# A change to a kernel

A Trainium2 kernel in raw Bass. Each change is traced through the code before it is run; then its result is given, and at the end why.

## The inputs

From the reference program:

~~~python
D_MODEL = 1024
BATCH = 1
SEQ = 512
DEPTH = 1
GRID_W = 64
CTX_LEN = 256
GLA_HEADS = 4
GLA_DK = 64
GLA_DV = 128
GLA_KEY = GLA_HEADS * GLA_DK
GLA_VAL = GLA_HEADS * GLA_DV
GLA_RANK = 16
GLA_CHUNK = 64
GATE_NORMALIZER = 16.0
POOL_WINDOWS = (2, 4, 8, 16)
POOL_GROUPS = 4
POOL_CH = 128
POOL_WIDTH = POOL_GROUPS * POOL_CH
N_BRANCHES = 2
N_EXPERTS = 16
D_EXPERT = 1024
EC_CAPACITY = 2
EPS = 1e-6
CTX_COLS = (GLA_KEY, GLA_VAL, GLA_RANK, GLA_RANK)
N_CTX_COLS = GLA_KEY + GLA_VAL + 2 * GLA_RANK
ALL_COLS = (N_CTX_COLS, GLA_KEY, GLA_VAL, POOL_WIDTH, N_BRANCHES * D_MODEL)
D_IN = N_CTX_COLS + GLA_KEY + GLA_VAL + POOL_WIDTH + N_BRANCHES * D_MODEL
DEPTH_2 = 2
HEAD_DIM = 64
ROPE_THETA = 10000.0
NORM_EPS = 1e-6
QUERY_BLOCK = 128
N_MEM = 256
SWA_HEADS = 8
SWA_KV_HEADS = 2
SWA_WINDOW = 128
NSA_HEADS = 8
NSA_KV_GROUPS = 2
NSA_CMP_BLOCK = 32
NSA_CMP_STRIDE = 16
NSA_SEL_BLOCK = 64
NSA_N_SEL = 16
NSA_WINDOW = 512
NSA_FORCE_BONUS = 1e4
MLA_HEADS = 8
N_BRANCH = 3
def setup_inputs(seed=0):
    out = dict(first_inputs(seed))
    for name, value in second_inputs(seed + 1).items():
        if name != "x":
            out[name + "_2"] = value
    return out
def setup_inputs(seed=0):
    import zlib
    import numpy as np
    out = dict(_drawn_inputs(seed))
    spreads = {}
    factors = {'ctx': 2.72,
     'c_ctx': 3.761,
     'norm1_g': 6.382,
     'norm2_g': 7.023,
     'b_decay': 6.935,
     'gla_norm_g': 8.0,
     'swa_sinks_2': 5.187,
     'nsa_pe_k_2': 8.0,
     'nsa_pe_v_2': 2.712,
     'mla_q_norm_2': 4.65,
     'mla_kv_norm_2': 2.802,
     'norm_xattn_2': 3.425}
    for name, (base, spread) in spreads.items():
        noise = np.random.default_rng([zlib.crc32(name.encode()), seed]).standard_normal(out[name].shape)
        drawn = base * np.exp(spread * noise) if base else spread * noise
        out[name] = jnp.asarray(drawn.astype(out[name].dtype))
    for name, factor in factors.items():
        out[name] = (out[name] * factor).astype(out[name].dtype)
    return out
~~~

## The kernel

This version passes the check below. Parts that the changes do not touch are left out, as marked.

~~~python
from contextlib import ExitStack
import concourse.bass as bass
from concourse import mybir
import numpy as np
F32 = mybir.dt.float32
I32 = mybir.dt.int32
U32 = mybir.dt.uint32
ALU = mybir.AluOpType
ACT = mybir.ActivationFunctionType
AX = mybir.AxisListType
P = 128
T, D, CTX, MEM = 512, 1024, 256, 256
KD, TT = D // P, T // P
# ... lines 14 to 16 left out
E, CAP, FE = 16, 2 * T // 16, 1024
LAYERS = 2
HEADS, HD = 8, 64
NCMP = (T - 32) // 16 + 1
# ... lines 21 to 34 left out
SLOTS = SLOTS_ONE + E * SLOTS_EXPERT + LAYERS * SLOTS_LAYER
def numbered(stages):
    first, n = {}, 0
    for name, count in stages:
        first[name] = n
# ... lines 40 to 48 stand in the diff
    ("kcvc", 2), ("b_fm", 12), ("cmp", 4), ("ot1", 4), ("merge1", 16),
    ("kr", 2), ("lat", 5), ("rms_q", 1), ("rms_kv", 1), ("q_fm", 16), ("k_fm", 8), ("v_mla", 4),
    ("ot2", 4), ("merge2", 16), ("out", 8),
    ("rms_x", 1), ("rms_m", 1), ("xq", 4), ("xk", 4), ("xv", 2), ("ot3", 4), ("xo", 8),
    ("rms_f", 1), ("gu", 2 * NFF), ("down", 8)])
BANKS = 3
BANK0 = 5
# ... lines 56 to 77 left out
def constants():
    c = np.zeros((P, N_CST), np.float32)
    r = np.arange(P)
    def put(arr, at, name, v):
        o, w = at[name]
        arr[:, o:o + w] = v
# ... lines 84 to 124 left out
def two_blocks(nc, stream, xT_d, ctxT_d, memT_d, pos_d, cst_d, cs1_d, cse_d, inv_d, pr1_d, pr2_d, out_d):
    ctx = ExitStack()
    with ctx:
        def sb(name, shape, dt=F32):
            return ctx.enter_context(nc.sbuf_tensor(name, shape, dt))
        def sem(name):
            return ctx.enter_context(nc.semaphore(name))
# ... lines 132 to 136 left out
        sq = sb("sq", [P, 2, T])
        rstd = sb("rstd", [P, 2, T])
        sig = sb("sig", [P, 2, T])
# ... lines 140 to 146 stand in the diff
            a = arena[:, where[0]:where[0] + n]
            where[0] += n
            assert where[0] <= ARENA, where[0]
            return a.rearrange(dims, **sizes) if dims else a
        pr1 = carve(N_PR1)
        mods = carve(96, "p (n c) -> p n c", c=2)
# ... lines 153 to 158 stand in the diff
        kall = kq[:, 0:1536].rearrange("p (m t) -> p m t", m=2)
        qx = kq[:, 1536:2560].rearrange("p (m t) -> p m t", m=2)
# ... lines 161 to 166 left out
        oT = arena[:, where[0] - 3072:where[0] - 1024].rearrange("p (m t) -> p m t", m=4)
        qm = carve(2048, "p (d t) -> p d t", d=4)
        km = carve(2048, "p (d t) -> p d t", d=4)
# ... lines 170 to 175 stand in the diff
        pa = [poolreg[:, 1280 + 1920 * b:1280 + 1920 * (b + 1)] for b in range(2)]
        posi = y[:, 7, :].bitcast(I32)
        yflat = y[:, :, :].rearrange("p k t -> p (k t)")
        inv = yflat[:, 0:2048].rearrange("p (g t) -> p g t", g=4)
        pT = yflat[:, 2048:4096].rearrange("p (g t) -> p g t", g=4)
        kdT = yflat[:, 0:3072].rearrange("p (m d c) -> p m d c", m=6, d=4)
# ... lines 182 to 199 stand in the diff
        pr2 = carve(N_PR2)
        Q = carve(4096, "p (m t) -> p m t", m=8)
        K = carve(4096, "p (m t) -> p m t", m=8)
        V = carve(2048)
        vtok = V[:, 0:TT * 408].rearrange("p (m n) -> p m n", m=TT)
        vmla = V.rearrange("p (m n) -> p m n", m=TT)
# ... lines 206 to 215 left out
        vcmp = carve(P)
# ... lines 217 to 222 left out
        def c_(name):
            o, w = CST[name]
            return cst[:, o:o + w]
        def p1(name, i=None):
            o, w = PR1[name]
            return pr1[:, o:o + w] if i is None else pr1[:, o + i:o + i + 1]
# ... lines 229 to 231 left out
        def ce_(name):
            o, w = CSE[name]
            return cse[:, o:o + w]
# ... lines 235 to 239 left out
        loaded_pos = sem("loaded_pos")
        loaded_pr2 = sem("loaded_pr2")
# ... lines 242 to 248 stand in the diff
        ctx_made = sem("ctx_made")
        gates_made = sem("gates_made")
# ... lines 251 to 261 left out
        o_squared = sem("o_squared")
        rstd_o = sem("rstd_o")
# ... lines 264 to 272 stand in the diff
        scored, biased, exped, cmp_masked = sem("scored"), sem("biased"), sem("exped"), sem("cmp_masked")
# ... lines 274 to 286 left out
            def bank(self, n):
                return bank[:, BANK0 + n % BANKS, :]
            def wait_made(self, eng, n):
                eng.wait_ge(self.made_sem, self.base + n + 1)
            def wait_taken(self, eng, n):
                eng.wait_ge(self.taken_sem, self.base + n + 1)
        def units():
            out = []
            for qt in range(TT):
                for hh in range(HEADS):
                    g, t = hh // 4, hh % 4
                    r = slice(64 * g, 64 * g + 64)
# ... lines 299 to 305 stand in the diff
                    for hh in range(HEADS):
                        g, t = hh // 4, hh % 4
                        r = slice(64 * g, 64 * g + 64)
                        u = dict(sec=1, qt=qt, h=hh, scale=HD ** -0.5, sink=None, gate=(qt, 3 * hh + branch),
# ... lines 310 to 333 stand in the diff
                u["nb"] = -(-u["nk"] // P)
# ... lines 335 to 343 left out
        def _(sp):
# ... lines 345 to 354 left out
        def _(pe):
            class Weights:
                def __init__(self, slots_before):
                    self.rot0, self.pos, self.seen, self.back = slots_before, 0, 0, 0
                def tile(self, n=1):
                    s = self.pos // SLOT
                    assert (self.pos + n - 1) // SLOT == s
                    if s == self.seen:
                        pe.wait_ge(landed[s % RING], self.rot0 * 16 + 16 * (s // RING + 1))
                        self.seen += 1
                    a = ring[:, s % RING, (self.pos % SLOT) * P:(self.pos % SLOT + n) * P]
                    self.pos += n
                    return a
# ... lines 368 to 371 left out
                def finish(self, tiles, slots):
# ... lines 373 to 379 left out
                    if n:
                        pe.drain().then_inc(slot_read, n)
            W = [None]
            N = [None]
            def mm(out, lhsT, rhs, start, stop, loose=False, hold=False):
                ins = pe.matmul(out, lhsT, rhs, start=start, stop=stop, skip_group_check=loose)
                return ins
            def release():
                n = W[0].pending()
                if n:
                    pe.drain().then_inc(slot_read, n)
            def begin(n):
                if n >= BANKS:
                    N[0].wait_taken(pe, n - BANKS)
                return N[0].bank(n)
# ... lines 395 to 408 left out
            def rms_sum(n, sq0, nk, width=T):
                b = begin(n)
                for k in range(nk):
                    pe.wait_ge(squared, sq0 + k + 1)
                    ins = mm(b[:, 0:width], c_("ones"), sq[:, k % 2, 0:width], k == 0, k == nk - 1)
                    ins.then_inc(summed, 1)
                pe.drain().then_inc(N[0].made_sem, 1)
            W[0] = Weights(0)
# ... lines 417 to 429 stand in the diff
            ch = lambda k: hc[:, k, :]
# ... lines 431 to 433 left out
            def gemm2(n):
                ws = [W[0].tile() for _ in range(KD)]
                for i, (src, w) in enumerate(((xh, T), (ch, CTX))):
# ... lines 437 to 439 left out
                    ins.then_inc(made1, 1)
# ... lines 441 to 451 left out
            for g in range(4):
                b = begin(n1("poolw", g))
                pe.wait_ge(pooled, g + 1)
                mm(b, pr1[:, pwo + P * g:pwo + P * (g + 1)], pT[:, g, :], True, True).then_inc(made1, 1)
            wuo = PR1["wup"][0]
            N[0].wait_taken(pe, n1("r", 1))
            for d in range(4):
                for i, (o, w) in enumerate(((CTX, T), (0, CTX))):
                    b = begin(n1("zk", 4 * d + i))
                    mm(b[:, 0:w], pr1[:, wuo + P * d:wuo + P * (d + 1)], rbuf[:, o:o + w], True, True
                       ).then_inc(made1, 1)
                pe.wait_ge(kd_made, d + 1)
                for i, (a, b_) in enumerate(((0, 4), (4, 6))):
# ... lines 465 to 467 left out
                    ins.then_inc(made1, 1)
            N[0].wait_taken(pe, n1("zk", 15))
            for i in range(11):
                for dr in range(2):
# ... lines 472 to 477 left out
                    ins.then_inc(made1, 1)
# ... lines 479 to 496 left out
            for u in range(17):
                if u < 16:
# ... lines 499 to 505 left out
                    ins.then_inc(made1, 1)
                if u >= 1:
                    intra(u - 1)
            for hh in range(4):
                b = begin(n1("rms_o", hh))
                pe.wait_ge(o_squared, hh + 1)
                mm(b, c_("ones"), osq[:, hh, :], True, True).then_inc(made1, 1)
# ... lines 513 to 527 left out
            for m in range(TT):
                for half in range(2):
# ... lines 530 to 532 left out
                    ins.then_inc(made1, 1)
# ... lines 534 to 539 left out
            ins.then_inc(made1, 1)
            b = begin(n1("affT"))
            pe.wait_ge(aff_made, 1)
            for m in range(TT):
                ins = pe.transpose(b[0:E, P * m:P * m + P], aff[:, 2, m, :], c_("ident"))
            ins.then_inc(made1, 1)
            b = begin(n1("slotT"))
            pe.wait_ge(slot_made, 1)
# ... lines 548 to 585 stand in the diff
                for i, src in enumerate((slot, affT)):
                    b = begin(n1("selw", 2 * p + i))
                    mm(b, cse[0:E, so + P * p:so + P * p + P], src, True, True).then_inc(made1, 1)
            N[0].wait_taken(pe, n1("selw", 15))
            pe.wait_ge(y_taken, E)
            for t in range(8):
                b = begin(n1("scatter", t))
                for p in range(8):
                    ins = mm(b, yexp[:, p, P * t:P * t + P], selw[:, p, :], p == 0, p == 7)
                ins.then_inc(made1, 1)
            rms_sum(n1("rms_f"), 3 * KD, KD)
            with pe.Fori(0, LAYERS) as l:
                W[0] = Weights(l * (SLOTS_LAYER // RING) + (SLOTS_ONE + E * SLOTS_EXPERT) // RING)
# ... lines 599 to 602 left out
                def rope(name, n_tiles, rhs, nk, perm, raw, m=P):
                    for i, (what, j) in enumerate(rope_order(n_tiles)):
                        if what == "raw":
                            gemm(no(name, i), rhs, nk)
                        else:
                            b = begin(no(name, i))
                            N[0].wait_taken(pe, no(name, rope_order(n_tiles).index(("raw", j))))
                            mm(b[0:m, :], c_(perm)[0:m, 0:m], raw(j)[0:m], True, True).then_inc(made2, 1)
                def attend(sec):
                    us = SECTION[sec]
                    first = us[0]["n"]
                    for s in range(len(us) + 3):
                        if s < len(us):
# ... lines 616 to 619 left out
                            mm(bank[:, n % 2, 0:u["nk"]], u["q"], u["k"], True, True).then_inc(scored, 1)
# ... lines 621 to 633 left out
                        if 2 <= s <= len(us) + 1:
                            u = us[s - 2]
                            n = u["n"]
                            pe.wait_ge(turned_out, ub + n + 1)
                            if s - 2 >= 2:
# ... lines 639 to 645 stand in the diff
                            qt = us[s - 3]["qt"]
                            n = no(f"ot{sec}", qt)
                            if qt >= 2:
                                N[0].wait_taken(pe, n - 2)
                            b = bank[:, 6 + qt % 2, :]
                            pe.wait_ge(tok_done, l * 16 + 4 * sec + qt + 1)
# ... lines 652 to 678 left out
                mm(b[:, 0:NCMP], p2("w2k"), cmp1[:, 0, 0:NCMP], True, True).then_inc(made2, 1)
                b = begin(no("cmp", 3))
                mm(b[0:NCMP, 0:P], cmp1[:, 1, 0:NCMP], p2("w2v"), True, True).then_inc(made2, 1)
# ... lines 682 to 687 left out
                mm(b, c_("permM"), lat[:, 5, :], True, True).then_inc(made2, 1)
# ... lines 689 to 727 left out
            for k in range(KD):
                pe.wait_ge(squared, SQ_ONE + LAYERS * SQ_LAYER + k + 1)
                mm(b, c_("ones"), sq[:, k % 2, :], k == 0, k == KD - 1).then_inc(summed, 1)
            pe.drain().then_inc(made1, 1)
        @block.scalar
        def _(act):
# ... lines 734 to 741 left out
            def squares(src, nk, base, width=T, ready=None):
                for k in range(nk):
# ... lines 744 to 748 left out
                    act.activation(sq[:, k % 2, 0:width], src(k), ACT.Square).then_inc(squared, 1)
            def inv_root(N, n, slot_, features, width=T):
                N.wait_made(act, n)
                act.activation(rstd[:, slot_, 0:width], N.bank(n)[:, 0:width], ACT.Ln, bias=c_("eps"),
                               scale=1.0 / features).then_inc(N.taken_sem, 1)
                act.drain()
                act.activation(rstd[:, slot_, 0:width], rstd[:, slot_, 0:width], ACT.Exp, scale=-0.5
# ... lines 756 to 765 stand in the diff
            for g in range(4):
                N.wait_made(act, n1("g", g))
                act.activation(gT[:, g, :], N.bank(n1("g", g)), ACT.Silu).then_inc(taken1, 1)
            for d in range(4):
                act.wait_ge(la_in, d + 1)
                act.activation(las[:, 1, :], las[:, 0, :], ACT.Abs)
                act.drain()
                act.activation(las[:, 1, :], las[:, 1, :], ACT.Exp, scale=-1.0)
                act.drain()
# ... lines 775 to 789 left out
            for hh in range(4):
# ... lines 791 to 794 left out
                act.activation(rstd[:, hh % 2, :], N.bank(n), ACT.Ln, bias=c_("eps"), scale=1.0 / DV
                               ).then_inc(taken1, 1)
                act.drain()
# ... lines 798 to 809 left out
            squares(lambda k: x[:, k, :], KD, 2 * KD, ready=lambda k: N.wait_taken(act, n1("out", k)))
# ... lines 811 to 819 stand in the diff
                act.wait_ge(ang_made, i + 1)
                act.activation(c_t, s_, ACT.Sin, scale=0.5)
                act.activation(s_, s_, ACT.Sin).then_inc(sin_made, 1)
            with act.Fori(0, LAYERS) as l:
# ... lines 824 to 827 left out
                def attend(sec):
                    us = SECTION[sec]
                    for s in range(len(us) + 3):
# ... lines 831 to 842 left out
                        if 1 <= s <= len(us):
# ... lines 844 to 849 left out
                            act.activation(probsT[0:w, n % 2, 0:P * u["nb"]], bank[0:w, 2 + n % 2, 0:P * u["nb"]],
                                           ACT.Copy).then_inc(turned_out, 1)
                        if s >= 3 and us[s - 3]["last"]:
                            qt = us[s - 3]["qt"]
# ... lines 854 to 859 left out
                act.dma_start(pr2, pr2_d[bass.ds(l, 1)].rearrange("a p n -> p (a n)")).then_inc(loaded_pr2, 16)
# ... lines 861 to 863 left out
                act.activation(sgate, vtok[:, :, 384:408], ACT.Sigmoid).then_inc(sgate_made, 1)
# ... lines 865 to 867 left out
                for i in range(2):
# ... lines 869 to 871 left out
                    act.drain().then_inc(cmp_silu, 1)
# ... lines 873 to 898 left out
            act.wait_ge(made1, N_ONE + 1)
            act.activation(rstd[:, 0, :], bank[:, BANK0, :], ACT.Ln, bias=c_("eps"), scale=1.0 / D)
            act.drain()
# ... lines 902 to 904 left out
                act.dma_start(out_d[:, k, :], h[:, k, :]).then_inc(out_sem, 16)
# ... lines 906 to 911 stand in the diff
            for g, w in enumerate(WINDOWS):
                pool.wait_ge(pool_in, g + 1)
                u = pu[g].rearrange("p (r c) -> p r c", r=ROWS)
                src, at, lo = u, 0, 0
                s = 1
                lo, hi = 0, 80
                while s < w:
# ... lines 919 to 922 left out
                    pool.drain()
                    src, at, s = dst, 1 - at, 2 * s
                base = [pa[i].rearrange("p (r c) -> p r c", c=80)[:, :, 0:64] for i in range(2)]
                if at == 1:
                    keep = pa[1][:, 0:640].rearrange("p (r c) -> p r c", r=ROWS)
                    pool.tensor_copy(keep[:, :, 8:72], src[:, :, 8:72])
                    pool.drain()
                    src = keep
                pool.memset(pa[0], 0.0)
                pool.drain()
                pool.tensor_copy(base[0][:, 8:16, :], src[:, :, 8:72])
                pool.drain()
                src, at, s, lo, hi = base[0], 1, 1, 0, 24
                while s < w:
# ... lines 937 to 940 left out
                    pool.drain()
                    src, at, s = dst, 1 - at, 2 * s
                out = pT[:, g, :].rearrange("p (r c) -> p r c", r=ROWS)
                pool.tensor_tensor(out, src[:, 8:16, :], inv[:, g, :].rearrange("p (r c) -> p r c", r=ROWS), ALU.mult)
                pool.drain()
                pool.tensor_tensor(out, out, u[:, :, 8:72], ALU.subtract).then_inc(pooled, 1)
        @block.vector
        def _(dve):
            dr = dve.drain
            N = Numbers(ONE, made1, taken1, 0)
            n1 = N.no
            def take(N, n, out, src=None, m=P, width=512):
                N.wait_made(dve, n)
                dve.tensor_copy(out, N.bank(n)[0:m, 0:width] if src is None else src).then_inc(N.taken_sem, 1)
            def norm(src, dst, gain, slot_, nk, width=T, shift=None, inc=None):
# ... lines 956 to 960 left out
                if shift is not None:
                    dr()
                    for k in range(nk):
                        ins = dve.tensor_scalar(dst(k), dst(k), shift(k), None, ALU.add)
                        if inc is not None:
# ... lines 966 to 975 stand in the diff
                                         op0=ALU.add, op1=ALU.mult)
# ... lines 977 to 984 left out
            for g in range(4):
# ... lines 986 to 988 left out
                dve.tensor_copy(pu[g].rearrange("p (r c) -> p r c", r=ROWS)[:, :, 8:72],
                                N.bank(n1("pool", g)).rearrange("p (r c) -> p r c", r=ROWS)).then_inc(taken1, 1)
# ... lines 991 to 996 left out
            for j in range(2):
                N.wait_made(dve, n1("q", j))
                dve.tensor_scalar(qx[:, j, :], N.bank(n1("q", j)), DKH ** -0.5, None, ALU.mult).then_inc(taken1, 1)
# ... lines 1000 to 1002 left out
            for g in range(4):
                N.wait_made(dve, n1("poolw", g))
                dve.tensor_scalar(mixT[:, g, :], N.bank(n1("poolw", g)), p1("pool_scale", g), None, ALU.mult
                                  ).then_inc(taken1, 1)
            for d in range(4):
                if d >= 1:
                    dve.wait_ge(expo_out, d)
                for i, (o, w) in enumerate(((CTX, T), (0, CTX))):
                    n = n1("zk", 4 * d + i)
                    N.wait_made(dve, n)
                    dve.tensor_scalar(las[:, 0, o:o + w], N.bank(n)[:, 0:w], p1("b_decay", d), None, ALU.add
                                      ).then_inc(taken1, 1)
# ... lines 1015 to 1066 left out
            for u in range(16):
# ... lines 1068 to 1076 left out
                dr().then_inc(taken1, 1)
# ... lines 1078 to 1083 left out
            def merge(N, name, t, i, first, gate_no):
# ... lines 1085 to 1089 left out
                half = sig[:, (i // 2) % 2, :]
                if first:
                    dve.tensor_tensor(y[:, t, :], half, N.bank(n), ALU.mult).then_inc(N.taken_sem, 2)
                else:
                    dve.tensor_tensor(tmp[:, :], half, N.bank(n), ALU.mult)
                    dr()
                    dve.tensor_tensor(y[:, t, :], y[:, t, :], tmp[:, :], ALU.add).then_inc(N.taken_sem, 2)
# ... lines 1097 to 1099 left out
            for t in range(8):
                n = n1("out", t)
                N.wait_made(dve, n)
                dve.scalar_tensor_tensor(out=x[:, t, :], in0=N.bank(n), scalar=mods[:, 16 + t, 0:1], in1=x[:, t, :],
                                         op0=ALU.mult, op1=ALU.add).then_inc(taken1, 1)
# ... lines 1105 to 1115 left out
            dve.tensor_tensor(aff[:, 0, :, :], lg, stat[:, 0, :].rearrange("p (m o) -> p m o", o=1)
                              .to_broadcast([P, TT, E]), ALU.subtract).then_inc(taken1, 1)
# ... lines 1118 to 1123 left out
            dve.tensor_tensor(aff[:, 2, :, :], aff[:, 1, :, :], stat[:, 1, :].rearrange("p (m o) -> p m o", o=1)
                              .to_broadcast([P, TT, E]), ALU.mult).then_inc(aff_made, 1)
            N.wait_made(dve, n1("affT"))
            dve.tensor_copy(work, N.bank(n1("affT"))[0:E, :])
# ... lines 1128 to 1138 left out
            dve.tensor_tensor_scan(slot, work, mark, 0.0, ALU.mult, ALU.add)
            dr()
# ... lines 1141 to 1179 stand in the diff
                dr()
                dve.tensor_scalar(tmp[:, :], N.bank(a), ce_("cidx"), None, ALU.is_equal).then_inc(taken1, 1)
                dr()
                dve.tensor_tensor(selw[:, p, :], tmp[:, :], N.bank(b), ALU.mult).then_inc(taken1, 1)
            for t in range(8):
                n = n1("scatter", t)
                N.wait_made(dve, n)
                dve.scalar_tensor_tensor(out=x[:, t, :], in0=N.bank(n), scalar=mods[:, 40 + t, 0:1], in1=x[:, t, :],
                                         op0=ALU.mult, op1=ALU.add).then_inc(taken1, 1)
# ... lines 1189 to 1217 left out
            with dve.Fori(0, LAYERS) as l:
# ... lines 1219 to 1222 left out
                def rope(name, n_tiles, raw, out, cos_, sin_):
                    order = rope_order(n_tiles)
                    for i, (what, j) in enumerate(order):
# ... lines 1226 to 1232 left out
                        else:
                            dve.tensor_tensor(rope2, N.bank(n), sin_, ALU.mult)
                            dr()
                            dve.tensor_tensor(out(j), rope1[:, j % 2, :], rope2, ALU.add).then_inc(taken2, 1)
                def attend(sec):
                    us = SECTION[sec]
                    for s in range(len(us) + 2):
                        if s < len(us):
                            u = us[s]
                            n, nk, c8 = u["n"], u["nk"], slice(u["n"] % 8, u["n"] % 8 + 1)
# ... lines 1243 to 1245 left out
                                dve.tensor_tensor(S[:, nk - P:nk], S[:, nk - P:nk], c_("causal"), ALU.add)
# ... lines 1247 to 1262 left out
                            if u["kind"] == "cmp":
                                dve.wait_ge(exped, ub + n + 1)
                                dve.scalar_tensor_tensor(out=probs[:, n % 3, 0:nk], in0=probs[:, n % 3, 0:nk], scalar=1.0,
                                                         in1=c_("cmp_mul")[:, o:o + NCMP], op0=ALU.mult, op1=ALU.mult)
                                dr().then_inc(cmp_masked, 1)
                                dve.tensor_reduce(den[:, c8], probs[:, n % 3, 0:nk], AX.X, ALU.add)
# ... lines 1269 to 1275 stand in the diff
                                dve.tensor_tensor(den[:, c8], den[:, c8], esink[:, c8], ALU.add)
                                dr()
                            if u["kind"] == "cmp":
# ... lines 1279 to 1282 left out
                            if u["first"] and u["h"] == 0 and u["qt"] >= 2:
                                N.wait_made(dve, no(f"ot{sec}", u["qt"] - 2))
# ... lines 1285 to 1316 left out
                def blocks(i, name):
                    src = K[:, 2 + i, :]
                    win = bass.AP(tensor=src.tensor, offset=src.offset, ap=[list(src.ap[0]), [1, 32], [16, NCMP]])
                    dve.tensor_tensor(cmpb, win, p2(name).rearrange("p (j o) -> p j o", o=1)
                                      .to_broadcast([P, 32, NCMP]), ALU.add).then_inc(blocks_made, 1)
# ... lines 1322 to 1338 left out
                dve.tensor_tensor(lat[:, 5, :], rope1[:, 0, :], rope2, ALU.add).then_inc(taken2, 1)
# ... lines 1340 to 1355 left out
                def residual(name):
                    for t in range(8):
                        n = no(name, t)
                        N.wait_made(dve, n)
                        dve.tensor_tensor(x[:, t, :], N.bank(n), x[:, t, :], ALU.add).then_inc(taken2, 1)
# ... lines 1361 to 1387 left out
def weight_stream(w):
    stream = np.zeros((SLOTS, P, SLOT * P), np.float32)
    at = [0]
    def put(block, tiles=1):
        s, c = divmod(at[0], SLOT)
        stream[s, 0:block.shape[0], c * P:c * P + block.shape[1]] = block
        at[0] += tiles
    def fm(m, c0, k=KD, width=P):
        for i in range(k):
            put(m[P * i:P * i + P, c0:c0 + width])
    def columns_of(m, parts):
        return np.concatenate([m[:, a:b] for a, b in parts], axis=1)
    def quads(m, k):
        for i in range(k):
            put(m[P * i:P * i + P], 4)
# ... lines 1403 to 1410 stand in the diff
    fm(win, P)
    r = np.zeros((D, P), np.float32)
    r[:, 0:16], r[:, 32:48] = win[:, 768:784], win[:, 784:800]
    fm(r, 0)
# ... lines 1415 to 1419 left out
    for t in range(8):
        fm(win, 2080 + P * t)
        fm(w["w_gla_proj"][0], P * t, 4)
        fm(win, 3104 + P * t)
        fm(w["w_pool_proj"][0], P * t, 4)
    for t in range(8):
# ... lines 1426 to 1438 stand in the diff
        win = w["w_in_2"][l]
        def head_pairs(c0):
            for t in range(4):
                fm(columns_of(win, [(c0 + 64 * t, c0 + 64 * t + 64), (c0 + 64 * t + 256, c0 + 64 * t + 320)]), 0)
# ... lines 1443 to 1466 left out
        for hh in range(HEADS):
            fm(w["mla_w_q_b_2"][l], MLA_D * hh, 3, MLA_D)
        for hh in range(HEADS):
# ... lines 1470 to 1492 left out
def small_weights(w):
    p1 = np.zeros((P, N_PR1), np.float32)
    def put(arr, at, name, v):
        o, n = at[name]
        arr[:, o:o + n] = v
# ... lines 1498 to 1520 left out
def kernel(**inputs):
# ... lines 1522 to 1525 left out
    p1, p2 = small_weights(w)
# ... lines 1527 to 1540 left out
~~~

## The check

Each version is built for the chip and then run in the instruction-level simulator with its race detector on. The run must end, and the outputs must be finite and agree with the reference within bounds. A version can fail by a data race, a semaphore race, a deadlock, NaN or inf, wrong values, a read of memory that it has not written, or a refusal by the build. The simulator fills memory that was never written with NaN and refuses most reads of bytes that still belong to an earlier tile. The race detector takes semaphore waits and drains, with what follows from them, as order. Queue order serves between TensorE's matmuls and transposes, except in the row-tile case below; on another engine it does not order a compute instruction's write after an earlier compute instruction's read, whatever the distance. It also counts as data races, when nothing orders them, two engines on one PSUM bank and 32-partition quadrant, reads included; two matmuls from different row tiles of one tiling mode into one bank and quadrant; and two Pool instructions in which different Q7 cores both read or both write the same 16 partitions, the cores being counted from each operand's start partition. A wait on an engine's compute instruction covers its earlier compute instructions. Most reads of SBUF or PSUM bytes last written under another tensor's name are refused, padding included.

## Change 1, to the kernel above

~~~diff
--- before.py
+++ after.py
@@ -40,9 +40,9 @@
         n += count
     return first, n
 ONE, N_ONE = numbered([
-    ("ada", 1), ("rms_x", 1), ("rms_c", 1), ("pool", 4), ("k", 4), ("r", 2), ("q", 2), ("v", 6), ("g", 4),
+    ("ada", 3), ("adaT", 3), ("rms_x", 1), ("rms_c", 1), ("pool", 4), ("k", 4), ("r", 2), ("q", 2), ("v", 6), ("g", 4),
     ("poolw", 4), ("zk", 16), ("kv", 22), ("s", 16), ("rms_o", 4), ("merge", 32), ("out", 8),
-    ("rms_2", 1), ("h2k", 8), ("logits", 1), ("affT", 1), ("slotT", 1), ("selw", 16), ("scatter", 8),
+    ("rms_2", 1), ("h2k", 8), ("logits", 1), ("affT", 1), ("slotT", 1), ("gather", 16), ("selw", 16), ("scatter", 8),
     ("rms_f", 1)])
 LAY, N_LAY = numbered([
     ("rms_mix", 1), ("a_fm", 10), ("v", 4), ("ot0", 4), ("merge0", 16),
@@ -140,7 +140,7 @@
         tmp = sb("tmp", [P, T])
         y = sb("y", [P, KD, T])
         bank = ctx.enter_context(nc.psum_tensor("bank", [P, 8, 512], F32))
-        ARENA = 28000
+        ARENA = 28096
         arena = sb("arena", [P, ARENA])
         where = [0]
         def carve(n, dims=None, **sizes):
@@ -153,6 +153,7 @@
         amp = carve(24, "p (s n) -> p s n", s=3)
         moe_from = where[0]
         cs1 = carve(N_CS1)
+        c2 = carve(KD * 32, "p (k c) -> p k c", k=KD)
         hc = carve(2048, "p (k t) -> p k t", k=KD)
         qe = hc.rearrange("p k t -> p (k t)").rearrange("p (d t) -> p d t", d=4)
         kq = carve(2560)
@@ -170,6 +171,7 @@
         decay = carve(48, "p (d c) -> p d c", d=4)
         gT = carve(2048, "p (m t) -> p m t", m=4)
         mixT = carve(2048, "p (m t) -> p m t", m=4)
+        adar = arena[:, where[0] - 2048:where[0] - 512].rearrange("p (i n) -> p i n", i=3)
         poolreg = carve(6144)
         SS = poolreg.rearrange("p (d c e) -> p d c e", d=4, c=12)
         pu = [poolreg[:, 640 * (g % 2):640 * (g % 2) + 640] for g in range(4)]
@@ -182,18 +184,19 @@
         where[0] = moe_from
         cse = carve(N_CSE)
         h2k = carve(4096, "p (m n) -> p m n", m=TT)
-        xsT = carve(512, "p (k c) -> p k c", k=8)
-        aT = carve(512, "p (k c) -> p k c", k=8)
-        sg = carve(512)
-        selx = carve(TT * CAP, "p (m c) -> p m c", m=TT)
-        yexp = carve(8 * D, "p (e n) -> p e n", e=8)
-        selw = carve(8 * T, "p (e t) -> p e t", e=8)
+        xs_all = carve(8 * D, "p (e k c) -> p e k c", e=8, k=KD)
+        yexp = xs_all.rearrange("p e k c -> p e (k c)")
+        xsT = carve(D, "p (k c) -> p k c", k=KD)
+        sg = carve(2 * 512, "p (b n) -> p b n", b=2)
+        acts = carve(FE)
+        aT = carve(FE, "p (k c) -> p k c", k=8)
+        selx = carve(TT * E * CAP, "p (m e c) -> p m e c", m=TT, e=E)
+        selw = arena[:, where[0] - 8 * T:where[0]].rearrange("p (e t) -> p e t", e=8)
         rows = carve(4 * T, "p (a t) -> p a t", a=4)
         affT, work, slot, mark = [rows[0:E, i, :] for i in range(4)]
         aff = carve(3 * TT * E, "p (a m e) -> p a m e", a=3, m=TT)
         stat = carve(2 * TT, "p (a m) -> p a m", a=2)
-        slot_tok = carve(TT * 18, "p (m e) -> p m e", m=TT)
-        slot_col = carve(TT)
+        slot_tok = carve(TT * E, "p (m e) -> p m e", m=TT)
         top8 = carve(8)[0:E, :]
         where[0] = 0
         cosT, sinT, cosM, sinM = [carve(T) for _ in range(4)]
@@ -242,7 +245,7 @@
         loaded_mem = sem("loaded_mem")
         made1, taken1 = sem("made1"), sem("taken1")
         made2, taken2 = sem("made2"), sem("taken2")
-        c2_ready = sem("c2_ready")
+        c2_zero, c2_ready = sem("c2_zero"), sem("c2_ready")
         squared, summed = sem("squared"), sem("summed")
         rstd_made = sem("rstd_made")
         h_made = sem("h_made")
@@ -264,9 +267,10 @@
         o_made = sem("o_made")
         affx, affe = sem("affx"), sem("affe")
         aff_made, slot_made = sem("aff_made"), sem("slot_made")
-        sel_ready, xs_made, xs_taken = sem("sel_ready"), sem("xs_made"), sem("xs_taken")
+        sel_ready, xs_taken = sem("sel_ready"), sem("xs_taken")
         gate_made, up_made, silu_made = sem("gate_made"), sem("up_made"), sem("silu_made")
         a_ready, y_made, y_taken = sem("a_ready"), sem("y_made"), sem("y_taken")
+        a_turned, aT_ready = sem("a_turned"), sem("aT_ready")
         x_made = sem("x_made")
         ang_made, sin_made = sem("ang_made"), sem("sin_made")
         layer_done = sem("layer_done")
@@ -299,7 +303,7 @@
                     k0 = max(0, qt - 1)
                     out.append(dict(sec=0, qt=qt, h=hh, q=Q[r, t, P * qt:P * qt + P], k=K[r, 0, P * k0:P * (qt + 1)],
                                     nk=P * (qt + 1 - k0), scale=HD ** -0.5, kind="window",
-                                    v=[vtok[:, j, 64 * g:64 * g + 64] for j in range(k0, qt + 1)], sink=hh,
+                                    v=[vtok[:, j, 0:P] for j in range(k0, qt + 1)], vc=64 * g, sink=hh,
                                     gate=None, first=True, col=64 * hh, last=hh == HEADS - 1))
             for qt in range(TT):
                 for branch in range(3):
@@ -310,24 +314,24 @@
                                  first=branch == 0, col=64 * hh, last=branch == 2 and hh == HEADS - 1)
                         if branch == 0:
                             u.update(q=Q[r, t, P * qt:P * qt + P], k=cmp1[r, 2, 0:NCMP], nk=NCMP, kind="cmp",
-                                     v=[vcmp[0:NCMP, 64 * g:64 * g + 64]])
+                                     v=[vcmp[0:NCMP, :]], vc=64 * g)
                         else:
                             u.update(q=Q[r, 4 + t, P * qt:P * qt + P], k=K[r, branch - 1, 0:P * (qt + 1)],
-                                     nk=P * (qt + 1), kind="causal",
-                                     v=[vtok[:, j, 128 * branch + 64 * g:128 * branch + 64 * g + 64]
-                                        for j in range(qt + 1)])
+                                     nk=P * (qt + 1), kind="causal", vc=64 * g,
+                                     v=[vtok[:, j, P * branch:P * branch + P] for j in range(qt + 1)])
                         out.append(u)
             for qt in range(TT):
                 for hh in range(HEADS):
                     out.append(dict(sec=2, qt=qt, h=hh, q=Q[0:MLA_D, hh, P * qt:P * qt + P],
                                     k=K[0:MLA_D, hh, 0:P * (qt + 1)], nk=P * (qt + 1), scale=MLA_D ** -0.5,
-                                    kind="causal", v=[vmla[:, j, 64 * hh:64 * hh + 64] for j in range(qt + 1)],
+                                    kind="causal", v=[vmla[:, j, P * (hh // 2):P * (hh // 2) + P] for j in range(qt + 1)],
+                                    vc=64 * (hh % 2),
                                     sink=None, gate=None, first=True, col=64 * hh, last=hh == HEADS - 1))
             for qt in range(TT):
                 for hh in range(4):
                     out.append(dict(sec=3, qt=qt, h=hh, q=Q[:, hh, P * qt:P * qt + P], k=K[:, hh, 0:MEM], nk=MEM,
                                     scale=P ** -0.5, kind="full",
-                                    v=[vmla[:, j, P * hh:P * hh + P] for j in range(2)],
+                                    v=[vmla[:, j, P * hh:P * hh + P] for j in range(2)], vc=0,
                                     sink=None, gate=None, first=True, col=P * hh, last=hh == 3))
             for i, u in enumerate(out):
                 u["n"] = i
@@ -417,13 +421,21 @@
             N[0] = Numbers(ONE, made1, taken1, 0)
             n1 = N[0].no
             pe.wait_ge(c2_ready, 1)
-            for t in range(48):
+            for i in range(3):
+                b = begin(n1("ada", i))
                 for k in range(KD):
-                    ins = mm(bank[:, BANK0, 2 * t:2 * t + 2], W[0].tile(), p1("c2")[:, 2 * k:2 * k + 2],
-                             k == 0, k == KD - 1)
-                if t % 2:
-                    release()
-            pe.drain().then_inc(made1, 1)
+                    for j in range(4):
+                        ins = mm(b[32 * j:32 * j + 32, :], c2[:, k, :], W[0].tile(4), k == 0, k == KD - 1)
+                    if k < KD - 1:
+                        release()
+                ins.then_inc(made1, 1)
+                release()
+            for i in range(3):
+                N[0].wait_taken(pe, n1("ada", i))
+                b = begin(n1("adaT", i))
+                for q in range(4):
+                    ins = pe.transpose(b[:, P * q:P * q + P], adar[:, i, P * q:P * q + P], c_("ident"))
+                ins.then_inc(made1, 1)
             rms_sum(n1("rms_x"), 0, KD)
             rms_sum(n1("rms_c"), KD, KD, CTX)
             xh = lambda k: h[:, k, :]
@@ -548,38 +560,43 @@
             for m in range(TT):
                 ins = pe.transpose(b[:, E * m:E * m + E], slot[:, P * m:P * m + P], c_("ident")[0:E, 0:E])
             ins.then_inc(made1, 1)
-            def gather():
-                for k in range(KD):
+            for k in range(KD):
+                for half in range(2):
+                    b = begin(n1("gather", 2 * k + half))
                     for m in range(TT):
-                        ins = mm(bank[:, 0, CAP * k:CAP * k + CAP], h2k[:, m, P * k:P * k + P], selx[:, m, :],
+                        if k == 0 and half == 0:
+                            pe.wait_ge(sel_ready, m + 1)
+                        ins = mm(b, h2k[:, m, P * k:P * k + P],
+                                 selx[:, m, 8 * half:8 * half + 8, :].rearrange("p e c -> p (e c)"),
                                  m == 0, m == TT - 1)
-                ins.then_inc(xs_made, 1)
-            pe.wait_ge(sel_ready, 1)
-            gather()
+                    ins.then_inc(made1, 1)
+            N[0].wait_taken(pe, n1("gather", 15))
             with pe.Fori(0, E // 2) as pair:
                 W[0] = Weights(pair * (2 * SLOTS_EXPERT // RING) + SLOTS_ONE // RING)
-                for j in range(2):
-                    e = pair * 2 + j
-                    pe.wait_ge(xs_taken, e + 1)
-                    for b_no, made in ((1, gate_made), (2, up_made)):
-                        for f in range(8):
-                            for k in range(KD):
-                                ins = mm(bank[:, b_no, CAP * f:CAP * f + CAP], W[0].tile(), xsT[:, k, :],
-                                         k == 0, k == KD - 1)
-                            if f % 2:
-                                release()
-                        pe.drain().then_inc(made, 1)
-                    pe.wait_ge(sel_ready, e + 2)
-                    gather()
-                    pe.wait_ge(a_ready, e + 1)
-                    r = slice(64 * j, 64 * j + 64)
+                def both(b, lhs):
                     for k in range(8):
-                        w = [W[0].tile(4) for _ in range(2)]
-                        for half in range(2):
-                            ins = mm(bank[r, 3 + half, :], aT[:, k, :], w[half], k == 0, k == 7)
-                        if k % 2:
+                        for j in range(2):
+                            ins = mm(b[64 * j:64 * j + 64, :], lhs(k)[:, 64 * j:64 * j + 64], W[0].tile(4),
+                                     k == 0, k == 7)
+                        if k == 3:
                             release()
-                    pe.drain().then_inc(y_made, 1)
+                    return ins
+                pe.wait_ge(xs_taken, pair + 1)
+                for half in range(2):
+                    both(bank[:, half, :], lambda k: xsT[:, k, :]).then_inc(gate_made, 1)
+                    release()
+                    both(bank[:, 2 + half, :], lambda k: xsT[:, k, :]).then_inc(up_made, 1)
+                    release()
+                for half in range(2):
+                    pe.wait_ge(a_ready, pair * 2 + (half + 1))
+                    for k in range(4):
+                        ins = pe.transpose(bank[:, 4 + half, P * k:P * k + P],
+                                           acts[:, P * (4 * half + k):P * (4 * half + k) + P], c_("ident"))
+                    ins.then_inc(a_turned, 1)
+                pe.wait_ge(aT_ready, pair * 2 + 2)
+                for half in range(2):
+                    both(bank[:, 6 + half, :], lambda k: aT[:, k, :]).then_inc(y_made, 1)
+                    release()
                 W[0].finish(2 * TILES_EXPERT, 2 * SLOTS_EXPERT)
             so = CSE["pairsel"][0]
             for p in range(8):
@@ -639,7 +656,7 @@
                                 pe.wait_ge(o_taken, ub + n - 1)
                             for b in range(u["nb"]):
                                 w = min(P, u["nk"] - P * b)
-                                ins = mm(bank[:, 4 + n % 2, 0:u["w"]],
+                                ins = mm(bank[:, 4 + n % 2, 0:P],
                                          probsT[0:w, n % 2, P * b:P * b + P], u["v"][b], b == 0, b == u["nb"] - 1)
                             ins.then_inc(pv_made, 1)
                         if s >= 3 and us[s - 3]["last"]:
@@ -756,10 +773,11 @@
                                ).then_inc(rstd_made, 1)
             N = Numbers(ONE, made1, taken1, 0)
             n1 = N.no
-            act.activation(p1("c2"), p1("c2"), ACT.Silu).then_inc(c2_ready, 1)
+            act.wait_ge(c2_zero, 1)
+            act.activation(c2[:, :, 0:2], p1("c2").rearrange("p (k c) -> p k c", c=2), ACT.Silu).then_inc(c2_ready, 1)
             squares(lambda k: x[:, k, :], KD, 0)
             squares(lambda k: hc[:, k, :], KD, KD, CTX)
-            N.wait_taken(act, n1("ada"))
+            N.wait_taken(act, n1("adaT", 2))
             inv_root(N, n1("rms_x"), 0, D)
             inv_root(N, n1("rms_c"), 1, D, CTX)
             N.wait_taken(act, n1("v", 5))
@@ -811,9 +829,14 @@
             inv_root(N, n1("rms_2"), 0, D)
             act.wait_ge(affx, 1)
             act.activation(aff[:, 1, :, :], aff[:, 0, :, :], ACT.Exp).then_inc(affe, 1)
-            with act.Fori(0, E) as e:
-                act.wait_ge(gate_made, e + 1)
-                act.activation(sg, bank[:, 1, :], ACT.Silu).then_inc(silu_made, 1)
+            with act.Fori(0, E // 2) as pair:
+                for half in range(2):
+                    act.wait_ge(gate_made, pair * 2 + (half + 1))
+                    act.activation(sg[:, half, :], bank[:, half, :], ACT.Silu).then_inc(silu_made, 1)
+                for half in range(2):
+                    act.wait_ge(a_turned, pair * 2 + (half + 1))
+                    act.activation(aT[:, 4 * half:4 * half + 4, :].rearrange("p k c -> p (k c)"),
+                                   bank[:, 4 + half, :], ACT.Copy).then_inc(aT_ready, 1)
             squares(lambda k: x[:, k, :], KD, 3 * KD, ready=lambda k: N.wait_taken(act, n1("scatter", k)))
             inv_root(N, n1("rms_f"), 0, D)
             for i, (s_, c_t) in enumerate(((sinT, cosT), (sinM, cosM))):
@@ -906,6 +929,7 @@
             act.wait_ge(out_sem, 16 * KD)
         @block.gpsimd
         def _(pool):
+            pool.memset(c2, 0.0).then_inc(c2_zero, 1)
             pool.memset(poolreg, 0.0)
             pool.drain().then_inc(pool_zero, 1)
             pool.wait_ge(loaded_inv, 16)
@@ -966,10 +990,15 @@
                             ins.then_inc(inc, 1)
             dve.wait_ge(loaded, 16 * 5)
             dve.tensor_copy(gfinal[:, :], p1("gfinal"))
-            N.wait_made(dve, 0)
-            dve.tensor_tensor(mods, bank[:, BANK0, 0:96].rearrange("p (n c) -> p n c", c=2),
-                              p1("ada_b").rearrange("p (n c) -> p n c", c=1).to_broadcast([P, 48, 2]), ALU.add
-                              ).then_inc(taken1, 1)
+            for i in range(3):
+                take(N, n1("ada", i), adar[:, i, :])
+            for i in range(3):
+                n = n1("adaT", i)
+                N.wait_made(dve, n)
+                dve.tensor_tensor(mods[:, 16 * i:16 * i + 16, :].rearrange("p (j q) c -> p j q c", j=4),
+                                  N.bank(n).rearrange("p (q j r) -> p j q r", q=4, j=4)[:, :, :, 0:2],
+                                  p1("ada_b")[:, 16 * i:16 * i + 16].rearrange("p (j q c) -> p j q c", j=4, c=1)
+                                  .to_broadcast([P, 4, 4, 2]), ALU.add).then_inc(taken1, 1)
             dr()
             for i, (at, c, g) in enumerate(((8, 0, "g1"), (8, 1, "g1"), (32, 0, "g2"))):
                 dve.scalar_tensor_tensor(out=amp[:, i, :], in0=mods[:, at:at + 8, c], scalar=1.0, in1=p1(g),
@@ -1141,39 +1170,36 @@
             dve.tensor_tensor(slot, slot, mark, ALU.mult)
             dr()
             dve.tensor_scalar(slot, slot, 1.0, None, ALU.subtract).then_inc(slot_made, 1)
-            dve.memset(slot_tok, -1.0)
-            dr()
-            take(N, n1("slotT"), slot_tok[:, :, 0:E],
+            take(N, n1("slotT"), slot_tok,
                  src=N.bank(n1("slotT"))[:, 0:TT * E].rearrange("p (m e) -> p m e", m=TT))
             dr()
-            def select(e):
-                dve.tensor_copy(slot_col.rearrange("p (m e) -> p m e", e=1), slot_tok[:, :, bass.ds(e, 1)])
-                dr()
-                for m in range(TT):
-                    ins = dve.tensor_scalar(selx[:, m, :], ce_("iota"), slot_col[:, m:m + 1], None, ALU.is_equal)
-                dr().then_inc(sel_ready, 1)
-            def tokens():
-                dve.tensor_copy(xsT.rearrange("p k c -> p (k c)"), bank[:, 0, :]).then_inc(xs_taken, 1)
             dve.wait_ge(loaded_moe, 16)
-            select(0)
-            dve.wait_ge(xs_made, 1)
-            tokens()
-            select(1)
+            for m in range(TT):
+                dve.tensor_tensor(selx[:, m, :, :],
+                                  slot_tok[:, m, :].rearrange("p (e c) -> p e c", c=1).to_broadcast([P, E, CAP]),
+                                  ce_("iota").rearrange("p (e c) -> p e c", e=1).to_broadcast([P, E, CAP]),
+                                  ALU.is_equal).then_inc(sel_ready, 1)
+            for k in range(KD):
+                for half in range(2):
+                    take(N, n1("gather", 2 * k + half), xs_all[:, 4 * half:4 * half + 4, k, :],
+                         src=N.bank(n1("gather", 2 * k + half)).rearrange("p (e c) -> p e c", e=4))
+            dr()
             with dve.Fori(0, E // 2) as pair:
-                for j in range(2):
-                    e = pair * 2 + j
-                    dve.wait_ge(up_made, e + 1)
-                    dve.wait_ge(silu_made, e + 1)
-                    dve.tensor_tensor(aT.rearrange("p k c -> p (k c)"), sg, bank[:, 2, :], ALU.mult).then_inc(a_ready, 1)
-                    dve.wait_ge(xs_made, e + 2)
-                    tokens()
-                    select(e + 2)
-                    dve.wait_ge(y_made, e + 1)
-                    r = slice(64 * j, 64 * j + 64)
-                    for half in range(2):
-                        dve.tensor_copy(yexp[r, bass.ds(pair, 1), 512 * half:512 * half + 512],
-                                        bank[r, 3 + half:4 + half, :])
-                    dr().then_inc(y_taken, 1)
+                dve.tensor_copy(xsT.rearrange("p k c -> p (k c)"),
+                                xs_all[:, bass.ds(pair, 1), :, :].rearrange("p e k c -> p (e k c)")
+                                ).then_inc(xs_taken, 1)
+                for half in range(2):
+                    dve.wait_ge(up_made, pair * 2 + (half + 1))
+                    dve.wait_ge(silu_made, pair * 2 + (half + 1))
+                    dve.tensor_tensor(acts[:, 512 * half:512 * half + 512], sg[:, half, :], bank[:, 2 + half, :],
+                                      ALU.mult).then_inc(a_ready, 1)
+                dr()
+                for half in range(2):
+                    dve.wait_ge(y_made, pair * 2 + (half + 1))
+                    dve.tensor_copy(top8[:, half:half + 1], bank[0:E, 6 + half, 0:1])
+                    dve.tensor_copy(yexp[:, bass.ds(pair, 1), 512 * half:512 * half + 512],
+                                    bank[:, 6 + half:7 + half, :]).then_inc(y_taken, 1)
+                dr()
             for p in range(8):
                 a, b = n1("selw", 2 * p), n1("selw", 2 * p + 1)
                 N.wait_made(dve, b)
@@ -1269,7 +1295,7 @@
                         if s >= 2:
                             u = us[s - 2]
                             n, c8 = u["n"], slice(u["n"] % 8, u["n"] % 8 + 1)
-                            O = bank[:, 4 + n % 2, 0:u["w"]]
+                            O = bank[:, 4 + n % 2, u["vc"]:u["vc"] + u["w"]]
                             dst = otok[:, u["qt"] % 2, u["col"]:u["col"] + u["w"]]
                             dve.wait_ge(pv_made, ub + n + 1)
                             if u["sink"] is not None:
@@ -1403,8 +1429,10 @@
     def align(slots):
         at[0] = slots * SLOT
     ada, win = w["ada_w"][0], w["w_in"][0]
-    for t in range(48):
-        fm(ada, P * t)
+    for i in range(3):
+        for k in range(KD):
+            for j in range(4):
+                put(ada[P * k:P * k + P, 512 * (4 * i + j):512 * (4 * i + j + 1)], 4)
     for g in range(4):
         fm(win, 1568 + P * g)
     fm(win, 0)
@@ -1426,13 +1454,12 @@
         fm(w["w_out"][0], P * t)
     assert at[0] == TILES_ONE
     align(SLOTS_ONE)
-    for e in range(E):
-        for name in ("w_gate_e", "w_up_e"):
-            for f in range(8):
-                fm(w[name][0, e], P * f)
-        for k in range(8):
-            for half in range(2):
-                put(w["w_down_e"][0, e, P * k:P * k + P, 512 * half:512 * half + 512], 4)
+    for e in range(0, E, 2):
+        for half, name in ((0, "w_gate_e"), (0, "w_up_e"), (1, "w_gate_e"), (1, "w_up_e"),
+                           (0, "w_down_e"), (1, "w_down_e")):
+            for k in range(8):
+                for j in range(2):
+                    put(w[name][0, e + j, P * k:P * k + P, 512 * half:512 * half + 512], 4)
     for l in range(LAYERS):
         align(SLOTS_ONE + E * SLOTS_EXPERT + l * SLOTS_LAYER)
         start = at[0]
~~~

### Trace

1. Hunks in order.
- `ONE`: `ada` 3, new `adaT` 3, `gather` 16; with `BANK0 = 5`, `BANKS = 3`, stage n uses bank 5 + n % 3.
- `ARENA` 28096; new `c2` [128, 8, 32]; `adar` aliases words 0..1535 of `mixT`.
- Expert carves: `xs_all` and `yexp` share bytes; `selw` overlays `xsT`, `sg`, `acts`, `aT`, `selx`.
- Semaphores: `c2_zero`, `a_turned`, `aT_ready` added, `xs_made` removed.
- `units()`: `v` 128 columns wide, new `vc`.
- PE: `ada` in column tiles, `adaT` transposes, gather of all experts, pair loop on banks 0..7, PV output `0:P`.
- ACT: Silu into `c2`; pair loop with `sg`, `aT`.
- Pool: memset of `c2`.
- DVE: `adar`, `mods`, `selx`, `xs_all`, pair loop, a copy into `top8`, `O` at `vc`.
- Host: new weight order.

2. Space and overlay. `selw` is the last 8·512 = 4096 words before `rows`. Backwards: `selx` 4·16·64 = 4096, so `selw` equals `selx` exactly; step 1 overstated the overlay. `selx` is last read by the gather; the DVE waits for each gather stage in `take`, long before writing `selw`. The first-phase carve grows by 256 words, `ARENA` by 96. The total cannot be formed: `N_PR1`, `N_CS1`, `N_CSE` are left out. The expert phase from `cse` holds 4096 + 8192 + 4·1024 + 4096 + 2048 + 192 + 8 + 64 + 8 = 22800 words plus `N_CSE`.

3. Is `c2` written before it is read? Pool `memset(c2, 0.0).then_inc(c2_zero, 1)`, ACT `wait_ge(c2_zero, 1)`, Silu into columns 0:2, `c2_ready`, PE `wait_ge(c2_ready, 1)`. All 32 columns are written. The wait for the load of `pr1` on ACT stands in left-out lines ahead of the unchanged position.

4. `ada` matmuls. Stages 0, 1, 2 take banks 5, 6, 7. Each matmul is `c2[:, k, :]` [128, 32] against a [128, 512] tile, output partitions 32j..32j+31. Four groups are open in one bank; does `start` of j = 1 clear j = 0? The Trainium skill, "PSUM — Partial Sum Buffer", states that the cleared region is bank × written quadrants and that groups in different quadrants are independent, while groups inside one quadrant are not. Each j owns one quadrant. Tiles: 3·8·4·4 = 384 = 48·8, so `TILES_ONE` holds. `SLOT` and `pending()` are left out.

5. `adaT`. DVE `take` of stage i writes `adar[:, i, :]` and raises `taken1` to i + 1. PE waits `taken1 >= i + 1`, and `begin(3 + i)` waits the same value. All 128 partitions of `adar` are written. Transposed block q puts output 512(4i + j) + 128q + p, for vector r, at column 128q + 32j + r. That is `mods` row 16i + 4j + q, matching `(j q)` and `(q j r)`. `taken1` 1..6 come from the DVE in order; ACT's first increment follows `wait_taken(act, n1("adaT", 2))`, value 6. `mixT` overwrites `adar` from the DVE after `wait_made` of `poolw`, a later PE instruction than the transposes.

6. `slot_tok` and `selx`. The removed memset served only `select(16)` and `select(17)`; `take` fills all 64 words, then `dr()`. Four `is_equal` instructions raise `sel_ready` to 1..4; PE waits m + 1 in the first stage. Both inputs start at partition 0.

7. Gather. Output [128 features, 8 experts × 64] = 512 columns. `take` views it as e = 4, c = 128: pair, then two experts side by side, into `xs_all[:, 4·half.., k, :]`. Banks rotate through `begin`; PE waits for the last take before bank 5..7 are reused in the loop.

8. Pair loop, PE banks across trips. Trip p writes banks 0, 1 after `xs_taken >= p + 1`. The DVE copy that raises it follows DVE waits `silu_made >= 2p` and drains, so ACT's reads of trip p − 1 are done. Banks 2, 3: DVE reads of trip p − 1 are earlier DVE instructions, covered. Banks 4, 5: PE waited `aT_ready >= 2p` in trip p − 1. Banks 6, 7: the copies precede `dr()` and the `xsT` copy. In `both`, j = 0 and 1 write partitions 0..63 and 64..127 with K = 128: column tiles, disjoint quadrants. Tiles per pair: 6·8·2·4 = 384 = 2·192.

9. SBUF across trips. `xsT` rewrite in trip p + 1: DVE waited `y_made >= 2p + 2`, later than the gate and up matmuls. `acts` rewrite: the same wait covers the transposes. `sg` rewrite by ACT follows `gate_made`, which follows `xs_taken`, after the DVE drains. `aT` rewrite follows `a_turned` of the new trip, a PE instruction later than the old down matmuls. `yexp[:, pair]` overwrites `xs_all[:, pair]`, read by the DVE copy; the `dr()` after the `acts` products lies between. Counts: trip 0 waits 1, 2; trip 7 waits 15, 16; `y_taken` ends at 16 = E, as `pe.wait_ge(y_taken, E)` needs.

10. Engines on one bank inside a trip. ACT reads bank 0 while PE writes 2, then 1; DVE reads 2 while PE writes 1 or 3; ACT reads 4 while PE transposes into 5; DVE reads 6 while PE writes 7. No shared bank. After the loop `selw` stages write banks 5..7 through `begin`. Does trip 7's read of banks 6, 7 collide? Stage numbers: `gather` starts at 6 + 2 + 22 + 4 + 16 + 22 + 16 + 4 + 32 + 8 + 12 = 144, `selw` at 160, bank 5 + 160 % 3 = 6; stage 161 uses bank 7. `begin(160)` waits only for `taken1 >= 158`, met by the gather takes before the loop.

11. Following that. The old loop used banks 0..4 only, so no guard was needed. In trip 7 PE finishes the down matmuls into bank 7, `release()`, `finish(...)`, whose printed lines drain PE and raise `slot_read`; they wait on no DVE semaphore as printed (lines 373 to 379 are left out). Then `for p in range(8):` leads directly to `begin(n1("selw", 0))` and `mm` into bank 6, then bank 7. The DVE reads bank 6 after `y_made >= 15` and bank 7 after `y_made >= 16`, raising `y_taken`. PE's `wait_ge(y_taken, E)` stands after the `selw` loop. So the write to bank 7 and the DVE copy `bank[:, 7:8, :]` have no order; both become ready at nearly the same moment. Bank 6 is likewise unordered. The same page states that two engines on one bank and quadrant collide. The stage count could shift, but stages 160..162 cover all three banks, and `begin(162)` needs only `taken1 >= 160`, already met.

12. The `top8` copy reads [16, 1] from bank 6 + half after `y_made`; earlier DVE uses of `top8` have drains between. It adds a static read of those banks and no order.

13. Attention. PV output is now 128 wide; `O` reads `vc : vc + w`. Window and causal: 64g inside the 128 block; MLA head 7: block 384, offset 64, columns 448..511; section 3: `vc = 0`. The writer of `vcmp` is left out; both 64-column halves were read before under g = 0 and 1. Host order (half, name, k, j) matches step 8.

14. Weighing. Steps 3 to 9, 12 and 13 close. The `selw` matmuls into banks 6 and 7 are unordered against the DVE reads of trip 7 whatever the schedule, since no wait links them. Corrupt `yexp` values would show only later. The version should build and stop on a PSUM data race at the end of the pair loop.

Verdict before the run: it fails with a data race (chance of passing: 6 in 100).

### Result

The version failed with a data race.

~~~text
PsumBankConflict: PSUM bank conflict (core 0): PE WRITE(bank) and the earlier DVE READ(bank) both use PSUM bank 6, partitions 0-31, and nothing orders them: the earlier instruction is DVE instruction #407 and engine PE is only synchronized with DVE instructions through #405.
Prior Instruction I-9510 : DVE TensorCopy out=[dt.float32@arena_set:R[DVE_tmp_9493][[28096, 128], [1, 512]]] in=[dt.float32@bank_set+3072:[[4096, 128], [1, 512]]]  update:S[y_taken]++1
Current Instruction I-1527 :  PE Matmult wait:S[taken1]>=158 out=[dt.float32@bank_set+3072:[[4096, 128], [1, 512]]] in=[dt.float32@arena_set+23970:[[28096, 16], [1, 512]], dt.float32@arena_set+1442:[[28096, 16], [1, 128]]] start_tensor_calc=True stop_tensor_calc=True tile_size=(32, 128) tile_position=(0, 0)  update:S[made1]++1
~~~

## Trying a fix

Step 11 found this. The message's bank 6 (`bank` +3072) and `S[taken1]>=158` belong to `begin(n1("selw", 0))`; DVE #407 is the unordered `yexp` copy raising `y_taken`, beyond #405. The existing `pe.wait_ge(y_taken, E)` must precede the `selw` loop, covering bank 7 too.

~~~diff
--- before.py
+++ after.py
@@ -599,4 +599,5 @@
                     release()
                 W[0].finish(2 * TILES_EXPERT, 2 * SLOTS_EXPERT)
+            pe.wait_ge(y_taken, E)
             so = CSE["pairsel"][0]
             for p in range(8):
@@ -605,5 +606,4 @@
                     mm(b, cse[0:E, so + P * p:so + P * p + P], src, True, True).then_inc(made1, 1)
             N[0].wait_taken(pe, n1("selw", 15))
-            pe.wait_ge(y_taken, E)
             for t in range(8):
                 b = begin(n1("scatter", t))
~~~

Eight trips raise `y_taken` twice each, so the count reaches E = 16 after the last copy, covering both banks and the earlier `top8` reads. The DVE pair loop needs nothing from `selw`, so no deadlock arises, and the scatter still follows the wait. What remains is a fault hidden later, in `selw`, scatter or the widened attention output, which the failed run did not reach; traced steps find none. Chance of passing: 87 in 100.

The patched version passed the check.

The run confirms that the moved wait orders PE after the last reads of banks 6 and 7; the patched version was not run on a chip. The patch cures the fault and keeps the change whole. It makes stage 160 wait for the sixteenth `yexp` copy, although its bank 6 needs only the fifteenth. Waiting for 15 before stage 160 and for 16 before stage 161 would also order both banks.

## Why change 1 failed

The rule comes from the message and from the Trainium skill, "PSUM — Partial Sum Buffer": two engines on one bank and quadrant need an order. The earlier kernel had the same late wait, but its loop results sat in banks 3 and 4, which `selw` never uses.

A chip is exposed too: the matmul can overwrite expert results before the copy, or collide with it, which that page ties to status 1004 and wrong reads (not run).

The trace in hindsight. The forecast before the first run was right, and steps 10 and 11 decided it. Step 11 led with bank 7; the message names bank 6, and the patched version has neither race.

Step 1 is false in "`selw` overlays `xsT`, `sg`, `acts`, `aT`, `selx`": 4096 words overlay `selx` alone, as step 2 corrected.

Steps 3 (load wait on ACT), 4 (`SLOT`, `pending()`), 11 (`finish`), 12 (earlier `top8` uses) and 13 (`vcmp` writer) rested on left-out lines. The message shows that `finish` does not order PE after the copy; the pass of the patched version settles space and the other doubts in the simulator.

To carry over. When a change moves a loop's fixed PSUM banks into the range of a rotating bank counter, compute the banks of the first rotating stages after the loop. Check that the first write to each of those banks is ordered, by a wait or by a chain of waits, after the loop's last read of that bank, since the counter's own wait does not count reads that do not raise its semaphore.
